# Work split among the engines at the end of the tail stage: scale, affine and store of the last normalised half

A Trainium2 kernel in raw Bass, reviewed for correctness before it was run.

## The reference

~~~python
import math
import jax, jax.numpy as jnp
from jax import lax
import numpy as np
D_MODEL = 1024
BATCH = 1
SEQ = 256
DEPTH = 1
DEC_BATCH = 1
DEC_SEQ = 1024
PAST_LEN = 128
GRID_W = 64
RW_HEAD = 64
RW_HEADS = D_MODEL // RW_HEAD
RW_WIDTH = RW_HEADS * RW_HEAD
W_RANK = 64
A_RANK = 64
G_RANK = 128
DECAY_SCALE = math.exp(-0.5)
GN_EPS = 64e-5
ATT_HEAD = 128
ATT_Q_HEADS = D_MODEL // ATT_HEAD
ATT_KV_HEADS = 2
ATT_GROUP = ATT_Q_HEADS // ATT_KV_HEADS
ATT_Q = ATT_Q_HEADS * ATT_HEAD
ATT_KV = ATT_KV_HEADS * ATT_HEAD
Q_BLOCK = 128
ROPE_THETA = 10000.0
RMS_EPS = 1e-6
N_BRANCH = 2
D_FF = 4 * D_MODEL
LN_EPS = 1e-5
ALPHA = (2 * DEPTH) ** 0.25
BETA = (8 * DEPTH) ** -0.25
RW_SPLIT = [RW_WIDTH, RW_WIDTH, RW_WIDTH, 2 * W_RANK, 2 * A_RANK, G_RANK]
RW_COLS = sum(RW_SPLIT)
IN_SPLIT = [RW_COLS, ATT_Q, ATT_KV, ATT_KV, N_BRANCH * D_MODEL]
IN_COLS = sum(IN_SPLIT)
kernel_name = 'hybrid_rwkv7_axial_gqa_encoder'
def _offsets(sizes):
    out, acc = [], 0
    for s in sizes[:-1]:
        acc += s
        out.append(acc)
    return out
def _layernorm(x, g, b, eps):
    xf = x.astype(jnp.float32)
    mu = jnp.mean(xf, axis=-1, keepdims=True)
    var = jnp.mean(jnp.square(xf - mu), axis=-1, keepdims=True)
    return ((xf - mu) * lax.rsqrt(var + eps) * g + b).astype(x.dtype)
def _rmsnorm(x, g):
    xf = x.astype(jnp.float32)
    return (xf * lax.rsqrt(jnp.mean(xf * xf, axis=-1, keepdims=True) + RMS_EPS) * g).astype(x.dtype)
def _wkv_scan(r, w, kh, ak, v, kt, reverse):
    T, B, H, N = r.shape
    def step(S, inp):
        r_t, w_t, kh_t, ak_t, v_t, kt_t = inp
        sk = jnp.einsum('bhvk,bhk->bhv', S, kh_t)
        S = S * w_t[:, :, None, :] - sk[..., None] * ak_t[:, :, None, :] + v_t[..., None] * kt_t[:, :, None, :]
        return S, jnp.einsum('bhvk,bhk->bhv', S, r_t)
    S0 = jnp.zeros((B, H, N, N), jnp.float32)
    _, o = lax.scan(step, S0, (r, w, kh, ak, v, kt), reverse=reverse)
    return o
def _rwkv7_branch(z, mu_prev, mu_next, w0, w_up, a0, a_up, g_up, k_k, k_a, r_k, gn_g, gn_b):
    B, T, _ = z.shape
    H, N, C = RW_HEADS, RW_HEAD, RW_WIDTH
    f32 = jnp.float32
    z_prev = jnp.pad(z[:, :-1], ((0, 0), (1, 0), (0, 0)))
    z_next = jnp.pad(z[:, 1:], ((0, 0), (0, 1), (0, 0)))
    z = z + mu_prev * (z_prev - z) + mu_next * (z_next - z)
    r, k, v, wd, ad, gd = jnp.split(z, _offsets(RW_SPLIT), axis=-1)
    w_log = w0 + jnp.einsum('btdr,drc->btdc', jnp.tanh(wd.reshape(B, T, 2, W_RANK)), w_up)
    decay = jnp.exp(-DECAY_SCALE * jax.nn.sigmoid(w_log.astype(f32)))
    a = jax.nn.sigmoid((a0 + jnp.einsum('btdr,drc->btdc', ad.reshape(B, T, 2, A_RANK), a_up)).astype(f32))
    g = jnp.einsum('btr,rc->btc', jax.nn.sigmoid(gd), g_up)
    kf = k.astype(f32)
    kappa = (kf * k_k).reshape(B, T, 1, H, N)
    kappa_hat = kappa / jnp.maximum(jnp.sqrt(jnp.sum(kappa * kappa, axis=-1, keepdims=True)), 1e-12)
    k_tilde = (kf[:, :, None, :] * (1.0 + (a - 1.0) * k_a)).reshape(B, T, 2, H, N)
    ak = a.reshape(B, T, 2, H, N) * kappa_hat
    decay = decay.reshape(B, T, 2, H, N)
    r_h = r.astype(f32).reshape(B, T, H, N)
    v_h = v.astype(f32).reshape(B, T, H, N)
    tm = lambda u: jnp.moveaxis(u, 1, 0)
    r_t, v_t, kh_t = tm(r_h), tm(v_h), tm(kappa_hat[:, :, 0])
    o_f = _wkv_scan(r_t, tm(decay[:, :, 0]), kh_t, tm(ak[:, :, 0]), v_t, tm(k_tilde[:, :, 0]), False)
    o_b = _wkv_scan(r_t, tm(decay[:, :, 1]), kh_t, tm(ak[:, :, 1]), v_t, tm(k_tilde[:, :, 1]), True)
    o = jnp.moveaxis(o_f + o_b, 0, 1)
    o = _layernorm(o, gn_g.reshape(H, N), gn_b.reshape(H, N), GN_EPS)
    bonus = jnp.sum(r_h * jnp.sum(k_tilde, axis=2) * r_k.reshape(H, N), axis=-1, keepdims=True) * v_h
    return ((o + bonus).reshape(B, T, C) * g).astype(z.dtype)
def _axial_rope(T):
    rows = T // GRID_W
    row = jnp.repeat(jnp.arange(rows, dtype=jnp.float32), GRID_W)
    col = jnp.tile(jnp.arange(GRID_W, dtype=jnp.float32), rows)
    half = ATT_HEAD // 2
    inv = ROPE_THETA ** (-jnp.arange(0, half, 2, dtype=jnp.float32) / half)
    ang = jnp.stack([row[:, None] * inv, col[:, None] * inv], axis=1)
    ang = jnp.broadcast_to(ang[:, :, None, :], (T, 2, 2, half // 2)).reshape(T, ATT_HEAD)
    return jnp.cos(ang), jnp.sin(ang)
def _apply_rope(x, cos, sin):
    xs = x.reshape(x.shape[:-1] + (2, 2, ATT_HEAD // 4))
    rot = jnp.stack([-xs[..., 1, :], xs[..., 0, :]], axis=-2).reshape(x.shape)
    return (x * cos[None, :, None, :] + rot * sin[None, :, None, :]).astype(x.dtype)
def _attention_branch(q, k, v, q_norm, k_norm):
    B, T, _ = q.shape
    q = _rmsnorm(q.reshape(B, T, ATT_Q_HEADS, ATT_HEAD), q_norm)
    k = _rmsnorm(k.reshape(B, T, ATT_KV_HEADS, ATT_HEAD), k_norm)
    v = v.reshape(B, T, ATT_KV_HEADS, ATT_HEAD)
    cos, sin = _axial_rope(T)
    q = _apply_rope(q, cos, sin)
    k = _apply_rope(k, cos, sin)
    qb = q.reshape(B, T // Q_BLOCK, Q_BLOCK, ATT_KV_HEADS, ATT_GROUP, ATT_HEAD)
    qb = jnp.moveaxis(qb, 1, 0)
    scale = ATT_HEAD ** -0.5
    def block(qi):
        s = jnp.einsum('bqhgd,bkhd->bhgqk', qi, k).astype(jnp.float32) * scale
        p = jax.nn.softmax(s, axis=-1).astype(v.dtype)
        return jnp.einsum('bhgqk,bkhd->bqhgd', p, v)
    o = lax.map(block, qb)
    return jnp.moveaxis(o, 0, 1).reshape(B, T, ATT_Q)
def _encoder_layer(x, w_in, rw_mu_prev, rw_mu_next, rw_w0, rw_w_up, rw_a0, rw_a_up, rw_g_up,
                   rw_k_k, rw_k_a, rw_r_k, rw_gn_g, rw_gn_b, q_norm, k_norm,
                   w_proj_rwkv, w_proj_attn, w_out, ln1_g, ln1_b, w_ff1, w_ff2, ln2_g, ln2_b):
    B, T, D = x.shape
    z = jnp.einsum('btd,dc->btc', x, w_in)
    z_rw, q, k, v, gate_logits = jnp.split(z, _offsets(IN_SPLIT), axis=-1)
    o_rw = _rwkv7_branch(z_rw, rw_mu_prev, rw_mu_next, rw_w0, rw_w_up, rw_a0, rw_a_up, rw_g_up,
                         rw_k_k, rw_k_a, rw_r_k, rw_gn_g, rw_gn_b)
    o_att = _attention_branch(q, k, v, q_norm, k_norm)
    gates = jax.nn.sigmoid(gate_logits.astype(jnp.float32)).astype(x.dtype).reshape(B, T, N_BRANCH, D)
    merged = (gates[:, :, 0] * jnp.einsum('btc,cd->btd', o_rw, w_proj_rwkv)
              + gates[:, :, 1] * jnp.einsum('btc,cd->btd', o_att, w_proj_attn))
    mix = jnp.einsum('btd,de->bte', merged, w_out)
    h = _layernorm(ALPHA * x + mix, ln1_g, ln1_b, LN_EPS)
    ff = jnp.einsum('btf,fd->btd', jnp.square(jax.nn.relu(jnp.einsum('btd,df->btf', h, w_ff1))), w_ff2)
    return _layernorm(ALPHA * h + ff, ln2_g, ln2_b, LN_EPS)
def _trunk(x, params):
    h = x
    for l in range(DEPTH):
        h = _encoder_layer(h, *[p[l] for p in params])
    return h
def setup_inputs(seed: int = 0) -> dict:
    key = jax.random.key(seed)
    ks = iter(jax.random.split(key, 40))
    f32 = jnp.float32
    def nrm(shape, scale):
        return jax.random.normal(next(ks), shape, f32) * scale
    def unif(shape, lo, hi):
        return jax.random.uniform(next(ks), shape, f32, lo, hi)
    L, C, D = DEPTH, RW_WIDTH, D_MODEL
    return {
        'x_prompt': nrm((BATCH, SEQ, D), 1.0),
        'x_sample': nrm((DEC_BATCH, DEC_SEQ, D), 1.0),
        'w_in': nrm((L, D, IN_COLS), D ** -0.5),
        'rw_mu_prev': unif((L, RW_COLS), 0.0, 0.5),
        'rw_mu_next': unif((L, RW_COLS), 0.0, 0.5),
        'rw_w0': nrm((L, 2, C), 0.5) - 1.0,
        'rw_w_up': nrm((L, 2, W_RANK, C), 0.5 * W_RANK ** -0.5),
        'rw_a0': nrm((L, 2, C), 0.5),
        'rw_a_up': nrm((L, 2, A_RANK, C), 0.5 * A_RANK ** -0.5),
        'rw_g_up': nrm((L, G_RANK, C), G_RANK ** -0.5),
        'rw_k_k': 0.85 + nrm((L, C), 0.1),
        'rw_k_a': 1.0 + nrm((L, C), 0.1),
        'rw_r_k': nrm((L, C), 0.1),
        'rw_gn_g': 1.0 + nrm((L, C), 0.1),
        'rw_gn_b': nrm((L, C), 0.01),
        'q_norm': 1.0 + nrm((L, ATT_HEAD), 0.1),
        'k_norm': 1.0 + nrm((L, ATT_HEAD), 0.1),
        'w_proj_rwkv': nrm((L, C, D), BETA * C ** -0.5),
        'w_proj_attn': nrm((L, ATT_Q, D), BETA * ATT_Q ** -0.5),
        'w_out': nrm((L, D, D), BETA * D ** -0.5),
        'ln1_g': 1.0 + nrm((L, D), 0.1),
        'ln1_b': nrm((L, D), 0.01),
        'w_ff1': nrm((L, D, D_FF), BETA * D ** -0.5),
        'w_ff2': nrm((L, D_FF, D), BETA * D_FF ** -0.5),
        'ln2_g': 1.0 + nrm((L, D), 0.1),
        'ln2_b': nrm((L, D), 0.01),
    }
def reference(x_prompt, x_sample, w_in, rw_mu_prev, rw_mu_next, rw_w0, rw_w_up, rw_a0, rw_a_up,
              rw_g_up, rw_k_k, rw_k_a, rw_r_k, rw_gn_g, rw_gn_b, q_norm, k_norm,
              w_proj_rwkv, w_proj_attn, w_out, ln1_g, ln1_b, w_ff1, w_ff2, ln2_g, ln2_b):
    params = (w_in, rw_mu_prev, rw_mu_next, rw_w0, rw_w_up, rw_a0, rw_a_up, rw_g_up,
              rw_k_k, rw_k_a, rw_r_k, rw_gn_g, rw_gn_b, q_norm, k_norm,
              w_proj_rwkv, w_proj_attn, w_out, ln1_g, ln1_b, w_ff1, w_ff2, ln2_g, ln2_b)
    y_prompt = _trunk(x_prompt, params)
    y_sample = _trunk(x_sample, params)
    return (y_prompt, y_sample)
_drawn_inputs = setup_inputs
def setup_inputs(seed=0):
    import zlib
    import numpy as np
    out = dict(_drawn_inputs(seed))
    spreads = {}
    factors = {'rw_w0': 2.805,
     'rw_w_up': 8.0,
     'rw_a0': 2.978,
     'rw_a_up': 4.452,
     'rw_k_k': 22.137,
     'rw_k_a': 4.955,
     'rw_gn_g': 6.171,
     'rw_gn_b': 64.0,
     'q_norm': 8.0,
     'k_norm': 8.0,
     'w_proj_attn': 3.366,
     'ln1_b': 5.453,
     'ln2_b': 5.646}
    for name, (base, spread) in spreads.items():
        noise = np.random.default_rng([zlib.crc32(name.encode()), seed]).standard_normal(out[name].shape)
        drawn = base * np.exp(spread * noise) if base else spread * noise
        out[name] = __import__('jax').numpy.asarray(drawn.astype(out[name].dtype))
    for name, factor in factors.items():
        out[name] = (out[name] * factor).astype(out[name].dtype)
    return out
~~~

## The kernel before

This version passed the check below.

Parts that the change does not touch are left out, as marked.

~~~python
import math
from contextlib import ExitStack
import concourse.bass as bass
from concourse import mybir
F32 = mybir.dt.float32
ALU = mybir.AluOpType
ACT = mybir.ActivationFunctionType
AX = mybir.AxisListType
D = 1024
KT = D // 128
SEQ_S, SEQ_P = 1024, 256
T = SEQ_S + SEQ_P
SPANS = [(0, 512), (512, 512), (1024, 256)]
PAIRS = 8
CH = 64
GT = 4 * CH
NCH = T // CH
DECAY_SCALE = math.exp(-0.5)
GN_EPS, RMS_EPS, LN_EPS = 64e-5, 1e-6, 1e-5
ALPHA = 2 ** 0.25
QH, KVH, HD = 8, 2, 128
ATT_SCALE = HD ** -0.5
FFN = 8
B_R, B_K, B_V, B_LOW, B_Q, B_AK, B_AV, B_GATE = 0, 8, 16, 24, 27, 35, 37, 39
C_ID, C_PERM, C_ONES, C_BONES = 0, 128, 256, 384
C_MSK = 512
C_STR = C_MSK + 256
C_SEL = C_STR + 32
C_EPS = C_SEL + 2
C_ID64 = C_EPS + 4
C_CEN = C_ID64 + 64
NCONST = C_CEN + 64
(P_MP, P_MN, P_W0, P_A0, P_KK, P_KA, P_RK, P_GG, P_GB) = (0, 3, 6, 8, 10, 11, 12, 13, 14)
P_OM, P_OKA = 15, 18
NPAIR = 15
G_MP, G_MN, G_QK, G_L1G, G_L1B, G_L2G, G_L2B = 0, 3, 6, 16, 24, 32, 40
NGLOB = 48
G_OM = 48
# ... lines 39 to 64 left out
class Stage:
# ... lines 66 to 73 left out
    def sb(self, name, *shape):
        return self.ctx.enter_context(self.nc.sbuf_tensor(f"{self.tag}_{name}", list(shape), F32))
    def psum(self):
        return self.ctx.enter_context(self.nc.psum_tensor(f"{self.tag}_ps", [128, 8, 512], F32))
    def sem(self, name):
        self.used.append(self.nc.alloc_semaphore(f"{self.tag}_{name}"))
# ... lines 80 to 86 left out
class Late:
    def __init__(self, nc):
        def sem(name):
            return nc.alloc_semaphore(f"late_{name}")
# ... lines 91 to 108 left out
def attention_stage(nc, hbm, xT, cst, glob, w, ahead, late):
    with Stage(nc, "at", late.passed) as st:
        NH = QH + KVH
        HEADS = (*range(QH, NH), *range(QH))
# ... lines 113 to 134 left out
        NG = QH + KVH
        TILES = [(h, 128 * i, 0, SEQ_S) for h in range(QH) for i in range(8)]
        TILES += [(h, SEQ_S + 128 * i, SEQ_S, SEQ_P) for h in range(QH) for i in range(2)]
        NT = len(TILES)
        PARTS = 4
# ... lines 140 to 158 left out
        def _(sp):
# ... lines 160 to 168 left out
            sp.dma_start(cst[:, :], hbm["consts"]).then_inc(c_ready, 16)
            sp.dma_start(glob[:, 0:NGLOB], hbm["glob"]).then_inc(c_ready, 16)
            sp.dma_start(cos[:, :], hbm["cos"]).then_inc(tab_ready, 16)
            sp.dma_start(sin[:, :], hbm["sin"]).then_inc(tab_ready, 16)
# ... lines 173 to 354 left out
        def _(dve):
# ... lines 356 to 363 left out
            dve.wait_ge(c_ready, 32)
            ch.then(dve.tensor_tensor(glob[:, G_OM:G_OM + 3], glob[:, G_MP:G_MP + 3], glob[:, G_MN:G_MN + 3], ALU.add))
            ch.then(dve.tensor_scalar(glob[:, G_OM:G_OM + 3], glob[:, G_OM:G_OM + 3], -1.0, 1.0, ALU.mult, ALU.add))
            for i in range(NH):
                dve.wait_ge(z_ready, i + 1)
                dve.wait_ge(sq_done, i + 1)
                gcol = G_QK + (HEADS[i] >= QH)
                if i >= 2:
                    dve.wait_ge(head_done, i - 1)
                dve.tensor_scalar(zq[i % 2][:, :], set_of(ps, z_bank(i)), glob[:, gcol:gcol + 1], None, ALU.mult).then_inc(zq_done, 1)
                if i == 0:
                    dve.wait_ge(tab_ready, 32)
# ... lines 376 to 424 left out
def scaled_stage(nc, hbm, xT, cst, glob, low, pv, ring, ahead, late):
    with Stage(nc, "ra", late.passed) as st:
        HC = NCH // 2
# ... lines 428 to 435 left out
        P = [st.sb(f"P{d}", 128, NCH, CH + 1) for d in range(2)]
        Q = [st.sb(f"Q{d}", 128, NCH, CH + 1) for d in range(2)]
# ... lines 438 to 440 left out
        KH, R = 2 * CH, 3 * CH
# ... lines 442 to 454 left out
        USES = {6: ("w0", "w1", "w2", "L", "a0", "a1", "a2", "ss0", "ss2"), 7: ("w0", "w1", "w2", "a0", "a1", "a2", "ss1")}
# ... lines 456 to 640 left out
        def _(act):
# ... lines 642 to 671 left out
            for c in range(2):
                act.wait_ge(lz_ready, c + 1)
                act.activation(low[c][:, :], set_of(ps, 3 * c), ACT.Copy, scale=glob[:, G_OM + c:G_OM + c + 1]).then_inc(l_own, 1)
                if c == 0:
                    act.wait_ge(l_mixed, 1)
# ... lines 677 to 732 left out
        def _(dve):
# ... lines 734 to 741 left out
            for c in range(2):
                dve.wait_ge(l_own, c + 1)
                shift_mix(dve, ch, low[c], set_of(ps, 3 * c), glob[:, G_MP + c:G_MP + c + 1], glob[:, G_MN + c:G_MN + c + 1])
                dve.sem_inc(l_mixed, 1)
            def mix(p, c, x, parts):
# ... lines 747 to 763 left out
            def products(p, d):
# ... lines 765 to 770 left out
                for hf in range(2):
# ... lines 772 to 777 left out
                    for h in range(2):
                        rows = slice(64 * h, 64 * h + 64)
                        for x, c in ((ak, CH * h), (kt[d], CH - CH * h)):
                            dve.tensor_tensor(out[rows, :, c:c + CH], chunks(x, hf)[rows], dec[rows], ALU.mult).then_inc(ub_done, 1)
                    dve.tensor_tensor(out[:, :, KH:KH + CH], chunks(kh, hf), excl(P[0], hf) if d == 0 else incl(Q[1], hf),
                                      ALU.mult).then_inc(ub_done, 1)
# ... lines 784 to 829 left out
UCOLS = 8 * 6 * CH
POOL_COLS = 3 * UCOLS
# ... lines 832 to 841 left out
def gate_stage(nc, hbm, xT, cst, glob, ring, ahead, pool, ub_ready, late):
    with Stage(nc, "rg", late.passed) as st:
        H, Q, NU = T // 2, T // 4, 14
# ... lines 845 to 872 left out
        BATCH = ((0, 3), (3, 3), (6, 2))
        SLOTS = {}
# ... lines 875 to 882 left out
        ORDER = [piece for s in sorted(SLOTS) for piece in SLOTS[s]]
# ... lines 884 to 1073 left out
        def _(act):
# ... lines 1075 to 1110 left out
            for j in range(3):
                if j == 2:
                    act.wait_ge(z_low, 1)
                    act.activation(low, set_of(ps, 3), ACT.Copy, scale=glob[:, G_OM + 2:G_OM + 3]).then_inc(l_own, 1)
                pieces(j)
            for n in range(NU + 1):
# ... lines 1117 to 1229 left out
        def _(dve):
# ... lines 1231 to 1239 left out
            dve.wait_ge(l_own, 1)
            shift_mix(dve, lc, low, set_of(ps, 3), glob[:, G_MP + 2:G_MP + 3], glob[:, G_MN + 2:G_MN + 3])
            dve.sem_inc(l_mixed, 1)
            for b in range(3):
# ... lines 1244 to 1261 left out
def state_stage(nc, hbm, cst, pv, oR, ring, ahead, pool, ub_ready, xT, oa_ready, late):
    with Stage(nc, "rc", late.passed) as st:
        NSTEP = 2 * NCH
        U = 8
        ub = units_of(pool)
        SC = [st.sb(f"SC{i}", 128, U, 2, 2 * CH) for i in range(2)]
        KTt = [st.sb(f"KT{i}", 128, U, 2, CH) for i in range(2)]
        X = [st.sb(f"X{i}", 128, U, 2, CH) for i in range(2)]
        NF = st.sb("NF", 128, U, CH)
# ... lines 1271 to 1275 left out
        BB, UB, OB, CB = 0, 1, 2, 3
        ALTERNATE = (0, 4, 1, 5, 2, 6, 3, 7)
# ... lines 1278 to 1345 left out
        def _(pe):
            def scores(g, q):
# ... lines 1348 to 1356 left out
                for j in range(2):
                    for h in range(2):
                        rows = slice(64 * h, 64 * h + 64)
                        last = pe.matmul(ps[:, 4 + 2 * (q % 2) + h, 192 * j:192 * j + 192], x[rows, 2 * q + j, CH:3 * CH],
                                         x[rows, 2 * q + j, 3 * CH:6 * CH], start=True, stop=True)
                last.then_inc(sc_ready, 1)
            def values(g, u):
# ... lines 1364 to 1452 left out
        def _(act):
# ... lines 1454 to 1457 left out
            def evict(g):
                for h in range(2):
                    rows = slice(64 * h, 64 * h + 64)
                    act.activation(X[g % 2][rows, :, 1 - h, :], ps[rows, UB, :].rearrange("p (u n) -> p u n", n=CH),
                                   ACT.Copy).then_inc(v_done, 1)
            for q in range(4):
# ... lines 1464 to 1566 left out
def merge_stage(nc, hbm, cst, xT, oR, merged, ring, ahead, oa_ready, pool, hold, wt_ready, sums, late):
    with Stage(nc, "mg", late.passed) as st:
        H, Q, NU = T // 2, T // 4, 16
# ... lines 1570 to 1590 left out
        s_done, t_done, th_done = st.sems("s_done t_done th_done")
        sq_done, var_ready, ln_done, rt_done, scaled, biased, g_ready, normed = st.sems(
            "sq_done var_ready ln_done rt_done scaled biased g_ready normed")
        def phase(n):
            return n // 4
# ... lines 1596 to 1635 left out
        def _(sp):
# ... lines 1637 to 1664 left out
            for n in range(NU):
# ... lines 1666 to 1672 left out
                if n == 7:
                    sp.wait_ge(scaled, KT)
                    rw_gates(9)
                sp.wait_ge(z4, n + 1)
# ... lines 1677 to 1774 left out
        def _(act):
# ... lines 1776 to 1779 left out
            def norm(s):
                var, i = var_of(s), root_of(s)
                if var:
                    m, j = var
                    act.wait_ge(var_ready, 4 * m + j + 1)
                    if m and j == 0:
                        act.wait_ge(scaled, m)
                    act.activation(rt[:, Q * j:Q * j + Q], bank(VAR + j % 2), ACT.Ln, bias=cst[:, C_EPS + 1:C_EPS + 2],
                                   scale=1.0 / CH).then_inc(ln_done, 1)
# ... lines 1789 to 1824 left out
        def _(dve):
# ... lines 1826 to 1884 left out
            def norm(s):
                i, g = scale_of(s), g_of(s)
                if i is not None:
                    x = oR[:, i, :]
                    dve.wait_ge(rt_done, i + 1)
                    if i == 0:
                        dve.wait_ge(low_ready, 48)
                    dve.scalar_tensor_tensor(x, x, pcs[:, i, P_GG:P_GG + 1], rt[:, :], ALU.mult, ALU.mult).then_inc(scaled, 1)
                    dve.wait_ge(scaled, i + 1)
                    dve.wait_ge(bon_ready, 16 * i + 16)
                    dve.scalar_tensor_tensor(x, x, pcs[:, i, P_GB:P_GB + 1], bon[:, :], ALU.add, ALU.add).then_inc(biased, 1)
# ... lines 1896 to 1910 left out
                    join(n - 1, 0, 1, 1, bank(B2), z3, e6, e3, m3, f3)
                norm(7 * n + 1)
                if n:
                    direct(n - 1)
                if n == NU:
                    break
                norm(7 * n + 2)
                if n % 4 == 0 and n:
                    token_sum(f, 4)
                if n % 4 == 2 and n + 2 < NU:
                    if n == 6:
                        dve.wait_ge(normed, 16)
                    if n == 10:
                        dve.wait_ge(normed, 4 * KT)
                    token_sum(f + 1, 1)
                norm(7 * n + 3)
                norm(7 * n + 4)
                if n >= 12:
                    out_sum(n - 11)
                join(n, 0, 0, 0, bank(B1), z2, e1, e2, m2, f2)
                norm(7 * n + 5)
                join(n, 1, 1, 2, first(n), z7, e5, e7, m7, f7)
                norm(7 * n + 6)
                if n % 4 == 3 and n + 1 < NU:
                    if n == 7:
                        dve.wait_ge(normed, 4 * KT)
                    token_sum(f + 1, 2)
def tail_stage(nc, hbm, cst, glob, xT, merged, acc, ring, pool, hold, w_ready, sums, late):
    with Stage(nc, "tl", late.passed) as st:
        H, Q = T // 2, T // 4
        wt = weights_of_tail(pool)
        Th = hold[:, :].rearrange("p (t n) -> p t n", n=Q)
        spare = ring[:, :, :].rearrange("p c n -> p (c n)")
        cp = [spare[:, 3 * Q * i:3 * Q * i + 3 * Q].rearrange("p (c n) -> p c n", n=Q) for i in range(2)]
        tot, rstd = spare[:, 6 * Q:6 * Q + H], pool[:, 8 * D:8 * D + H]
        ps = st.psum()
        z1, z2, z3, z4, z5, z6, z7 = st.sems("z1 z2 z3 z4 z5 z6 z7")
        e1, e2, e3, e4, e5, e6, e7 = st.sems("e1 e2 e3 e4 e5 e6 e7")
        tn_done, end_part = st.sems("tn_done end_part")
        gp_sums, dve_sums, gp_scaled, gp_normed = st.sems("gp_sums dve_sums gp_scaled gp_normed")
        s_done, th_done, tx_done, relu_done, h_done = st.sems("s_done th_done tx_done relu_done h_done")
        tot_part, tot_done, mean_ready, centred, sq_done, sq_summed, var_ready, ln_done, r_done, scaled, normed, stored = st.sems(
            "tot_part tot_done mean_ready centred sq_done sq_summed var_ready ln_done r_done scaled normed stored")
        ones = cst[:, C_ONES:C_ONES + 128]
        NF1 = 2 * FFN
        def kind(n):
            if n < 8:
                return "out", n // 4, n % 4
            if n < 10:
                return "ff1", 0, n - 8
            if n >= LAST:
                return "ff2", NF1 - 1, n - LAST
            g, i = 1 + (n - 10) // 6, (n - 10) % 6
            return ("ff1", g, i) if i < 2 else ("ff2", g - 1, i - 2)
        LAST = 10 + 6 * (NF1 - 1)
        PAIRS_N = LAST + 4
        def first_of(g):
            return 8 if g == 0 else 10 + 6 * (g - 1)
        def ff1_count(n):
            return sum(kind(m)[0] == "ff1" for m in range(8, n))
        def depth(n):
            return 2 if kind(n)[0] == "ff2" else 4
        def half_of(n):
            what, g, _ = kind(n)
            return g if what == "out" else g // FFN
        def hid(g):
            b = 4 * (g % 2)
            return merged[:, b:b + 2, :].rearrange("p k (a n) -> p (k a) n", n=H)
        def hidT(g):
            b = 4 * (g % 2) + 2
            return merged[:, b:b + 2, :].rearrange("p k (a n) -> p (k a) n", n=Q)
        def weight(n, i, j, k):
            d = depth(n)
            at = (2 * i + j) * d * 128 + 128 * k
            return wt[n % 3][:, at:at + 128]
        def weights_of(n, i, j):
            d = depth(n) * 128
            return wt[n % 3][:, (2 * i + j) * d:(2 * i + j) * d + d]
        def wsum(n, s):
# ... lines 1990 to 2012 left out
        def bank(n, b):
            return ps[:, 3 * (n % 2) + b, 0:Q]
        N1H0, N1H1, N2H0, N2H1 = range(4)
        ENDS = (3, 7, first_of(FFN) + 5, PAIRS_N - 1)
        PER = (8, 2, 2)
        def norm_of(n, off, per_pair):
            for q in range(3):
                at = n - ENDS[q] - off[PER[q]]
                if 0 <= at < (8 // PER[q] if per_pair else 1):
                    return q, at * PER[q], PER[q]
            return None
        SUB, ADD, VAR, MUL = {8: 1, 2: 1}, {8: 1, 2: 1}, {8: 2, 2: 6}, {8: 3, 2: 7}
        def rows(q, k):
            y = xT if q < N2H0 else acc
            return y[:, k, H * (q % 2):H * (q % 2) + H]
        def squares(q, k):
            if q == N1H0:
                return acc[:, k // 2, H * (k % 2):H * (k % 2) + H]
            if q == N1H1:
                return acc[:, k, H:T]
            return xT[:, k, H * (q % 2):H * (q % 2) + H]
        def stat():
            return ps[:, 6:8, 0:Q]
        def two(x):
            return x.rearrange("p (a n) -> p a n", n=Q)
        block = st.block()
        @block.sync
        def _(sp):
            def load(n):
                what, g, p = kind(n)
                if what == "ff2":
                    sp.dma_start(wt[n % 3][:, 0:D], hbm["w_ff2"][g % FFN, p]).then_inc(w_ready[n % 3], 16)
                else:
                    src = hbm["w_out"][p] if what == "out" else hbm["w_ff1"][g % FFN, p]
                    sp.dma_start(wt[n % 3][:, :], src).then_inc(w_ready[n % 3], 16)
            def store(q):
                for k in range(KT):
                    sp.wait_ge(normed, 8 * q + k + 1)
                    sp.dma_start(hbm["y"][128 * k:128 * k + 128, H * (q % 2):H * (q % 2) + H], rows(q, k)).then_inc(stored, 16)
            for n in range(PAIRS_N):
                if n + 3 < PAIRS_N:
                    sp.wait_ge(z4, n + 1)
                    load(n + 3)
                if n == ENDS[N2H0] + 13:
                    store(N2H0)
            for k in (0, 1, 2, 6, 3, 4, 7, 5):
                if k < 6:
                    sp.wait_ge(normed, 8 * N2H1 + k + 1)
                else:
                    sp.wait_ge(gp_normed, k - 5)
                sp.dma_start(hbm["y"][128 * k:128 * k + 128, H:T], rows(N2H1, k)).then_inc(stored, 16)
            sp.wait_ge(stored, 16 * 2 * KT)
        @block.tensor
        def _(pe):
            def product(n, b, lhs, rhs, done, fresh):
                d = depth(n)
                for k in range(d):
                    last = pe.matmul(bank(n, b), lhs(k), rhs(k), start=(fresh and k == 0), stop=(k == d - 1), skip_group_check=True)
                last.then_inc(done, 1)
            def s_part(n, s):
                return lambda k: wsum(n, s)[:, 128 * k:128 * k + 128]
            def sums_ready(n, s):
                what, g, _ = kind(n)
                pe.wait_ge(s_done, 4 * n + s)
                if what == "out":
                    after(pe, tn_done, g * s)
                elif what == "ff1":
                    pe.wait_ge(th_done, 4 * (g // FFN) + s)
                else:
                    pe.wait_ge(tx_done, 8 * g + 8)
            def p1(n):
                what, g, _ = kind(n)
                pe.wait_ge(w_ready[n % 3], 16 * (n // 3) + 16)
                if what == "ff1":
                    pe.wait_ge(normed, 8 * (g // FFN) + 8)
                elif what == "ff2":
                    pe.wait_ge(h_done, 8 * g + 8)
                after(pe, e4, n - 1)
                product(n, 0, lambda k: weight(n, 0, 0, k), lambda k: tokens(n, 0, 0, k), z1, True)
            def means(n):
                mean = norm_of(n, SUB, False)
                if mean:
                    q = mean[0]
                    pe.wait_ge(tot_done, q + 1)
                    after(pe, ln_done, q)
                    for j in range(2):
                        last = pe.matmul(ps[:, 6 + j, 0:Q], ones, tot[:, Q * j:Q * j + Q], start=True, stop=True)
                    last.then_inc(mean_ready, 1)
            def variances(n):
                var = norm_of(n, VAR, False)
                if var:
                    q = var[0]
                    pe.wait_ge(sq_summed, 7 * q + 7)
                    pe.wait_ge(centred, 8 * q + 8)
                    for j in range(2):
                        last = pe.matmul(ps[:, 6 + j, 0:Q], ones, squares(q, 0)[:, Q * j:Q * j + Q], start=True, stop=True)
                    last.then_inc(var_ready, 1)
            p1(0)
            for n in range(PAIRS_N):
# ... lines 2112 to 2129 left out
                variances(n)
            pe.wait_ge(tot_done, N2H1 + 1)
            pe.wait_ge(ln_done, N2H1)
            for j in range(2):
                last = pe.matmul(ps[:, 6 + j, 0:Q], ones, tot[:, Q * j:Q * j + Q], start=True, stop=True)
# ... lines 2135 to 2137 left out
            for k in range(0, KT, 2):
                pe.wait_ge((gp_sums, dve_sums)[k // 4], k % 4 // 2 + 1)
                for j in range(2):
                    last = pe.matmul(ps[:, j, 0:Q], ones, squares(N2H1, k)[:, Q * j:Q * j + Q], start=(k == 0), stop=(k == KT - 2))
            last.then_inc(var_ready, 1)
        @block.scalar
        def _(act):
# ... lines 2145 to 2157 left out
            def root(q, source):
                act.wait_ge(var_ready, q + 1)
                if q:
                    act.wait_ge(scaled, 8 * q)
                act.activation(two(rstd[:, :]), source, ACT.Ln, bias=cst[:, C_EPS + 2:C_EPS + 3]).then_inc(ln_done, 1)
                act.wait_ge(ln_done, q + 1)
                act.activation(rstd[:, :], rstd[:, :], ACT.Exp, scale=-0.5).then_inc(r_done, 1)
            def square(q, k):
                act.wait_ge(centred, 8 * q + k + 1)
                act.activation(squares(q, k), rows(q, k), ACT.Square).then_inc(sq_done, 1)
            def affine(q, k):
                g, b = (G_L1G, G_L1B) if q < N2H0 else (G_L2G, G_L2B)
                act.wait_ge(scaled, 8 * q + k + 1)
                act.activation(rows(q, k), rows(q, k), ACT.Identity, bias=glob[:, b + k:b + k + 1],
                               scale=glob[:, g + k:g + k + 1]).then_inc(normed, 1)
            def norm(n):
                sub, var, mul = norm_of(n, SUB, True), norm_of(n, VAR, False), norm_of(n, MUL, True)
                if sub:
                    for k in range(sub[1], sub[1] + sub[2]):
                        square(sub[0], k)
                if var:
                    root(var[0], stat())
                if mul:
                    for k in range(mul[1], mul[1] + mul[2]):
                        affine(mul[0], k)
            for n in range(PAIRS_N):
                if kind(n)[0] == "ff1":
                    square_relu(n, 0, 0, e2)
                    copy(n, 0, 1, z6, e6)
                    copy(n, 0, 2, z7, e7)
                if n + 1 < PAIRS_N and kind(n + 1)[0] == "ff1":
                    copy(n + 1, 0, 0, z1, e1)
                if kind(n)[0] == "ff1":
                    square_relu(n, 1, 1, e5)
                    square_relu(n, 0, 1, e3)
                    square_relu(n, 1, 0, z4)
                norm(n)
            for k in range(KT):
                square(N2H1, k)
            root(N2H1, ps[:, 0:2, 0:Q])
            for k in range(6):
                affine(N2H1, k)
        @block.gpsimd
        def _(gp):
            def other_half(which):
                b = lambda i, j: merged[:, 4 * i:4 * i + 4, H + Q * j:H + Q * j + Q]
                t = lambda t: out_sums(1)[:, 4 * (t - 1):4 * t, :]
                if which == 1:
                    gp.tensor_tensor(t(1), b(0, 1), b(0, 0), ALU.subtract).then_inc(tn_done, 1)
                elif which == 2:
                    gp.wait_ge(tn_done, 1)
                    gp.tensor_tensor(t(2), b(1, 1), t(1), ALU.subtract).then_inc(tn_done, 1)
                elif which == 3:
                    gp.tensor_tensor(t(3), b(1, 1), b(0, 1), ALU.subtract).then_inc(tn_done, 1)
                else:
                    gp.wait_ge(tn_done, 2)
                    gp.tensor_tensor(t(4), b(1, 0), t(2), ALU.subtract).then_inc(tn_done, 1)
            def totals(n):
                for q in range(4):
                    p = n - (ENDS[q] - 3)
                    if 0 <= p < (3 if q == N2H1 else 4):
                        for e in (e2, e3, e4, e7):
                            gp.wait_ge(e, n + 1)
                        if p == 0:
                            after(gp, mean_ready, q)
                            gp.tensor_tensor(tot[:, :], rows(q, 0), rows(q, 4), ALU.add).then_inc(tot_part, 1)
                        else:
                            for i in range(2):
                                gp.wait_ge(tot_part, 6 * q + 2 * p - 1 + i)
                                gp.tensor_tensor(tot[:, :], tot[:, :], rows(q, p + 4 * i), ALU.add).then_inc(
                                    tot_done if p == 3 and i else tot_part, 1)
            def sum_squares(q, k):
                gp.wait_ge(sq_done, 8 * q + k + 1)
                if k:
                    after(gp, sq_summed, 7 * q + k - 1)
                    gp.tensor_tensor(squares(q, 0), squares(q, 0), squares(q, k), ALU.add).then_inc(sq_summed, 1)
            def scale(q, k):
                gp.wait_ge(r_done, q + 1)
                gp.tensor_tensor(rows(q, k), rows(q, k), rstd[:, :], ALU.mult).then_inc(scaled, 1)
            gp.wait_ge(s_done, 8)
            for which in (1, 2, 3, 4):
                other_half(which)
            for n in range(PAIRS_N):
                add, mul = norm_of(n, ADD, True), norm_of(n, MUL, True)
                if add:
                    for k in range(add[1], add[1] + add[2]):
                        sum_squares(add[0], k)
                if mul:
                    for k in range(mul[1], mul[1] + mul[2]):
                        scale(mul[0], k)
                totals(n)
            for k in (0, 2):
                gp.wait_ge(sq_done, 8 * N2H1 + k + 2)
                gp.tensor_tensor(squares(N2H1, k), squares(N2H1, k), squares(N2H1, k + 1), ALU.add).then_inc(gp_sums, 1)
            gp.wait_ge(r_done, N2H1 + 1)
            for k in (6, 7):
                gp.wait_ge(centred, 8 * N2H1 + k + 1)
                gp.tensor_tensor(rows(N2H1, k), rows(N2H1, k), rstd[:, :], ALU.mult).then_inc(gp_scaled, 1)
                gp.wait_ge(gp_scaled, k - 5)
                gp.tensor_scalar(rows(N2H1, k), rows(N2H1, k), glob[:, G_L2G + k:G_L2G + k + 1], glob[:, G_L2B + k:G_L2B + k + 1],
                                 ALU.mult, ALU.add).then_inc(gp_normed, 1)
        @block.vector
        def _(dve):
            def add_weights(n, which):
                a = lambda i, j: weights_of(n, i, j)
                if which == 1:
                    dve.wait_ge(w_ready[n % 3], 16 * (n // 3) + 16)
                    dve.tensor_tensor(wsum(n, 1), a(1, 0), a(1, 1), ALU.add).then_inc(s_done, 1)
                elif which == 2:
                    dve.wait_ge(s_done, 4 * n + 1)
                    dve.tensor_tensor(wsum(n, 2), wsum(n, 1), a(0, 0), ALU.subtract).then_inc(s_done, 1)
                elif which == 3:
                    dve.tensor_tensor(wsum(n, 3), a(0, 0), a(1, 0), ALU.subtract).then_inc(s_done, 1)
                else:
                    dve.wait_ge(s_done, 4 * n + 2)
                    dve.tensor_tensor(wsum(n, 4), a(0, 1), wsum(n, 2), ALU.subtract).then_inc(s_done, 1)
            def add_tokens(b, t, done, base, which):
                if which == 1:
                    dve.tensor_tensor(t(1), b(0, 1), b(0, 0), ALU.subtract).then_inc(done, 1)
                elif which == 2:
                    dve.wait_ge(done, base + 1)
                    dve.tensor_tensor(t(2), b(1, 1), t(1), ALU.subtract).then_inc(done, 1)
                elif which == 3:
                    dve.tensor_tensor(t(3), b(1, 1), b(0, 1), ALU.subtract).then_inc(done, 1)
                else:
                    dve.wait_ge(done, base + 2)
                    dve.tensor_tensor(t(4), b(1, 0), t(2), ALU.subtract).then_inc(done, 1)
            def wide_sums(src, half, dst, done, base, which):
                add_tokens(lambda i, j: src[:, 4 * i:4 * i + 4, H * half + Q * j:H * half + Q * j + Q],
                           lambda t: dst[:, 4 * (t - 1):4 * t, :], done, base, which)
            def hidden_sums(n):
                _, g, p = kind(n)
                base = 4 * ff1_count(n)
                dve.wait_ge(h_done, base + 4)
                for which in (1, 2, 3, 4):
                    add_tokens(lambda i, j: hidden(n, i, j), lambda t: hidT(g)[:, 2 * (t - 1) + p, :], tx_done, base, which)
            def gather(n, i, j, b, ready, done, first, before=None):
                what, g, p = kind(n)
                y = quarter(n, i, j)
                dve.wait_ge(ready, n + 1)
# ... lines 2298 to 2308 left out
            def last_total(k, j, ready, done):
                n, t = PAIRS_N - 1, tot[:, Q * j:Q * j + Q]
                if k == 3:
                    dve.wait_ge(tot_part, 6 * N2H1 + 5)
                else:
                    dve.wait_ge(end_part, (1, 2)[j])
                dve.wait_ge(ready, n + 1)
                dve.tensor_tensor(t, t, rows(N2H1, k)[:, Q * j:Q * j + Q], ALU.add).then_inc(done, 1)
            def centre(q, k):
                dve.wait_ge(mean_ready, q + 1)
                dve.tensor_tensor(two(rows(q, k)), two(rows(q, k)), stat(), ALU.subtract).then_inc(centred, 1)
            def scale(q, k):
                dve.wait_ge(r_done, q + 1)
                dve.tensor_tensor(rows(q, k), rows(q, k), rstd[:, :], ALU.mult).then_inc(scaled, 1)
            def centres(n, part):
                sub = norm_of(n, SUB, True)
# ... lines 2325 to 2337 left out
            for n in range(PAIRS_N):
# ... lines 2339 to 2347 left out
                    dve.wait_ge(z6, n + 1)
                    add_weights(n + 1, 1)
                    add_weights(n + 1, 2)
                if acc_kind:
                    gather(n, 1, 1, 2, z5, e5, True)
                    hidden_inputs(n, 1)
                    gather(n, 1, 1, 0, z7, e7, False, e5)
                else:
                    join(n, 1, 1, 2, 2, z5, e7, e5)
                if n + 1 < PAIRS_N and kind(n + 1)[0] != "ff1":
                    gather(n + 1, 0, 0, 0, z1, e1, True)
                if n + 1 < PAIRS_N:
                    add_weights(n + 1, 3)
                    add_weights(n + 1, 4)
                hidden_inputs(n, 2)
                if acc_kind:
                    gather(n, 0, 1, 2, z3, e3, False, e6)
                else:
                    join(n, 0, 1, 2, 1, z3, e6, e3)
                if n == PAIRS_N - 1:
                    last_total(3, 0, e2, end_part)
                    last_total(3, 1, e3, end_part)
                    last_total(7, 1, e7, tot_part)
                hidden_inputs(n, 3)
                centres(n, 0)
                if acc_kind:
                    gather(n, 1, 0, 0, z4, e4, True)
                if n == PAIRS_N - 1:
                    dve.wait_ge(tot_part, 6 * N2H1 + 6)
                    last_total(7, 0, e4, tot_done)
                if n >= 9 and kind(n - 1)[0] == "ff1":
                    hidden_sums(n - 1)
                hidden_inputs(n, 4)
                centres(n, 1)
            for k in range(KT):
                centre(N2H1, k)
            for k in (4, 6):
                dve.wait_ge(sq_done, 8 * N2H1 + k + 2)
                dve.tensor_tensor(squares(N2H1, k), squares(N2H1, k), squares(N2H1, k + 1), ALU.add).then_inc(dve_sums, 1)
            for k in range(6):
                scale(N2H1, k)
def encoder_layer(nc, hbm):
    for name, shape in (("o_att", [128, KT, T]), ("vrow", [T, KVH * HD]), ("gates", [2 * KT, 128, T]), ("gd", [128, T]), ("bon", [PAIRS, 128, T]),
                        ("ub", [PAIRS, 2, 128, NCH, 5 * CH]), ("ld", [PAIRS, 128, 2 * NCH * 32]),
                        ("nb", [PAIRS, 2, 128, NCH * 32]), ("rb", [PAIRS, 2, 128, NCH * 32])):
        hbm[name] = nc.dram_tensor(name, shape, F32).ap()
    with ExitStack() as ctx:
        def sb(name, *shape):
            return ctx.enter_context(nc.sbuf_tensor(name, list(shape), F32))
        xT = sb("xT", 128, KT, T)
        cst = sb("cst", 128, NCONST)
        glob = sb("glob", 128, NGLOB + 3)
        ring = sb("ring", 128, 3, D)
        ahead = [nc.alloc_semaphore(f"ahead{i}") for i in range(3)]
        ub_ready = [nc.alloc_semaphore(f"ub_ready{i}") for i in range(3)]
        wt_ready = [nc.alloc_semaphore(f"wt_ready{i}") for i in range(3)]
        oa_ready = nc.alloc_semaphore("oa_ready")
        late = Late(nc)
        attention_stage(nc, hbm, xT, cst, glob, ring, ahead, late)
        with ExitStack() as a:
            pv = a.enter_context(nc.sbuf_tensor("pv", [128, 2 * PAIRS * NCH], F32))
            with ExitStack() as b:
                low = [b.enter_context(nc.sbuf_tensor(f"low{i}", [128, T], F32)) for i in range(2)]
                scaled_stage(nc, hbm, xT, cst, glob, low, pv, ring, ahead, late)
            pool = a.enter_context(nc.sbuf_tensor("pool", [128, POOL_COLS], F32))
            gate_stage(nc, hbm, cst=cst, xT=xT, glob=glob, ring=ring, ahead=ahead, pool=pool, ub_ready=ub_ready, late=late)
            oR = a.enter_context(nc.sbuf_tensor("oR", [128, KT, T], F32))
            state_stage(nc, hbm, cst, pv, oR, ring, ahead, pool, ub_ready, xT, oa_ready, late)
            merged = a.enter_context(nc.sbuf_tensor("merged", [128, KT, T], F32))
            hold = a.enter_context(nc.sbuf_tensor("hold", [128, 4 * T], F32))
            sums = [first_sums_of(pool), a.enter_context(nc.sbuf_tensor("sums1", [128, 2 * D], F32))]
            merge_stage(nc, hbm, cst, xT, oR, merged, ring, ahead, oa_ready, pool, hold, wt_ready, sums, late)
            tail_stage(nc, hbm, cst, glob, xT, merged, oR, ring, pool, hold, wt_ready, sums, late)
        nc.clear_and_free_semaphores([*ahead, *ub_ready, *wt_ready, oa_ready, *late.all] + [s for used in late.passed for s in used])
        nc.all_engine_barrier()
def constants():
    import numpy as np
    c = np.zeros((128, NCONST), np.float32)
    p = np.arange(128)
    c[:, C_ID:C_ID + 128] = np.eye(128)
    for i in range(128):
# ... lines 2429 to 2458 left out
def lay_out(inp):
# ... lines 2460 to 2483 left out
    low0 = 3 * PAIRS
    a["glob"] = np.concatenate([mp[:, low0:], mn[:, low0:], cols(g["q_norm"]), cols(g["k_norm"]), np.zeros((128, 8), np.float32)] +
                               [cols(g[n]) for n in ("ln1_g", "ln1_b", "ln2_g", "ln2_b")], axis=1)
    per = [mp[:, c * PAIRS:(c + 1) * PAIRS] for c in range(3)] + [mn[:, c * PAIRS:(c + 1) * PAIRS] for c in range(3)]
# ... lines 2488 to 2493 left out
def kernel(**inputs):
# ... lines 2495 to 2499 left out
    hbm = {name: nc.dram_tensor(f"in_{name}", a.shape, mybir.dt.from_np(a.dtype), kind="ExternalInput").ap()
           for name, a in arrays.items()}
    hbm["y"] = nc.dram_tensor("out_y", (D, T), F32, kind="ExternalOutput").ap()
# ... lines 2503 to 2507 left out
~~~

## The change

The last half of the second layer norm (`N2H1`) used to hand row blocks 6 and 7 to GpSimd, which scaled them, applied gain and bias, and signalled `gp_normed`. The new version moves that work to the faster engines. The vector engine scales all eight blocks, the scalar engine applies gain and bias to blocks 0 to 6, and the vector engine finishes block 7 itself with one two-scalar `tensor_scalar`. The stores then go out in block order, with the last one waiting on a new semaphore, `last_normed`.

~~~diff
--- before.py
+++ after.py
@@ -1946,9 +1946,9 @@
         ps = st.psum()
         z1, z2, z3, z4, z5, z6, z7 = st.sems("z1 z2 z3 z4 z5 z6 z7")
         e1, e2, e3, e4, e5, e6, e7 = st.sems("e1 e2 e3 e4 e5 e6 e7")
         tn_done, end_part = st.sems("tn_done end_part")
-        gp_sums, dve_sums, gp_scaled, gp_normed = st.sems("gp_sums dve_sums gp_scaled gp_normed")
+        gp_sums, dve_sums, last_normed = st.sems("gp_sums dve_sums last_normed")
         s_done, th_done, tx_done, relu_done, h_done = st.sems("s_done th_done tx_done relu_done h_done")
         tot_part, tot_done, mean_ready, centred, sq_done, sq_summed, var_ready, ln_done, r_done, scaled, normed, stored = st.sems(
             "tot_part tot_done mean_ready centred sq_done sq_summed var_ready ln_done r_done scaled normed stored")
         ones = cst[:, C_ONES:C_ONES + 128]
@@ -2054,13 +2054,13 @@
                     sp.wait_ge(z4, n + 1)
                     load(n + 3)
                 if n == ENDS[N2H0] + 13:
                     store(N2H0)
-            for k in (0, 1, 2, 6, 3, 4, 7, 5):
-                if k < 6:
+            for k in range(KT):
+                if k < KT - 1:
                     sp.wait_ge(normed, 8 * N2H1 + k + 1)
                 else:
-                    sp.wait_ge(gp_normed, k - 5)
+                    sp.wait_ge(last_normed, 1)
                 sp.dma_start(hbm["y"][128 * k:128 * k + 128, H:T], rows(N2H1, k)).then_inc(stored, 16)
             sp.wait_ge(stored, 16 * 2 * KT)
         @block.tensor
         def _(pe):
@@ -2194,9 +2194,9 @@
                 norm(n)
             for k in range(KT):
                 square(N2H1, k)
             root(N2H1, ps[:, 0:2, 0:Q])
-            for k in range(6):
+            for k in range(KT - 1):
                 affine(N2H1, k)
         @block.gpsimd
         def _(gp):
             def other_half(which):
@@ -2248,15 +2248,8 @@
                 totals(n)
             for k in (0, 2):
                 gp.wait_ge(sq_done, 8 * N2H1 + k + 2)
                 gp.tensor_tensor(squares(N2H1, k), squares(N2H1, k), squares(N2H1, k + 1), ALU.add).then_inc(gp_sums, 1)
-            gp.wait_ge(r_done, N2H1 + 1)
-            for k in (6, 7):
-                gp.wait_ge(centred, 8 * N2H1 + k + 1)
-                gp.tensor_tensor(rows(N2H1, k), rows(N2H1, k), rstd[:, :], ALU.mult).then_inc(gp_scaled, 1)
-                gp.wait_ge(gp_scaled, k - 5)
-                gp.tensor_scalar(rows(N2H1, k), rows(N2H1, k), glob[:, G_L2G + k:G_L2G + k + 1], glob[:, G_L2B + k:G_L2B + k + 1],
-                                 ALU.mult, ALU.add).then_inc(gp_normed, 1)
         @block.vector
         def _(dve):
             def add_weights(n, which):
                 a = lambda i, j: weights_of(n, i, j)
@@ -2383,10 +2376,14 @@
                 centre(N2H1, k)
             for k in (4, 6):
                 dve.wait_ge(sq_done, 8 * N2H1 + k + 2)
                 dve.tensor_tensor(squares(N2H1, k), squares(N2H1, k), squares(N2H1, k + 1), ALU.add).then_inc(dve_sums, 1)
-            for k in range(6):
+            for k in range(KT):
                 scale(N2H1, k)
+            k = KT - 1
+            dve.wait_ge(scaled, 8 * N2H1 + KT)
+            dve.tensor_scalar(rows(N2H1, k), rows(N2H1, k), glob[:, G_L2G + k:G_L2G + k + 1], glob[:, G_L2B + k:G_L2B + k + 1],
+                              ALU.mult, ALU.add).then_inc(last_normed, 1)
 def encoder_layer(nc, hbm):
     for name, shape in (("o_att", [128, KT, T]), ("vrow", [T, KVH * HD]), ("gates", [2 * KT, 128, T]), ("gd", [128, T]), ("bon", [PAIRS, 128, T]),
                         ("ub", [PAIRS, 2, 128, NCH, 5 * CH]), ("ld", [PAIRS, 128, 2 * NCH * 32]),
                         ("nb", [PAIRS, 2, 128, NCH * 32]), ("rb", [PAIRS, 2, 128, NCH * 32])):
~~~

## The check

The check is the build for the chip, then a run in the instruction-level simulator with its race detector on. The run must end, and the outputs must be finite and agree with the reference within bounds. The ways it can end:

A. it passes
B. a data race: two accesses to the same memory (SBUF, PSUM or DRAM) that nothing orders, a PSUM bank conflict among them
C. a semaphore race: a wait that different increments can meet, or an increment or clear that is not ordered with a wait and can change what the wait sees
D. deadlock or hang: instructions wait on each other for ever, whether the build finds the cycle, the simulator stops, or the run times out
E. NaN or inf turns up in an output or on the way
F. wrong values: finite, but they differ from the reference by more than the check allows
G. a read of memory that was never written or still holds another tile's data, or an access out of bounds
H. the build refuses the kernel: no space, an operand or instruction that the hardware rules do not allow, or a check of the builder such as low-precision accumulation
I. the chip stops the program with an error

## The review, before the run

Constants: `N2H1` = 3, `KT` = 8, H = 640. `rows(3, k)` is `acc[:, k, 640:1280]` and `squares(3, k)` lies in `xT`, so the two do not overlap.

**`scaled`, the place of least trust, because two engines increment it.** GpSimd's `scale(q, k)` is reached only through `norm_of`, which loops `for q in range(3)`, so it adds 24. The vector engine now adds 8 instead of 6, for a total of 32. No vector increment can stand in for a GpSimd one. Vector `scale(3, k)` waits `r_done >= 4`, and that increment comes from `root(3)`, which first runs `act.wait_ge(scaled, 8 * q)` = 24. The waits in `affine(3, k)` are then 25 to 31, each met by one known vector instruction. The new `dve.wait_ge(scaled, 8 * N2H1 + KT)` is 32, which is met only when the scale of block 7 has completed. This wait also orders the read-after-write on the same engine between `scale(3, 7)` and the in-place `tensor_scalar`. The vector engine needs such a wait even within its own queue (Trainium skill, VectorE page).

**`normed`.** The scalar engine adds 8 for each of the three earlier halves and now 7 for the last, which makes 31. The sync engine's largest wait is 24 + 6 + 1 = 31, for k = 6. No shown wait asks for 32, and the total was 30 before.

**`last_normed`.** There is one increment, by the final vector instruction, and one wait for 1. Block 7 is read by its DMA only after that.

**`stored`.** Eight DMAs come from `store(N2H0)` and eight from the final loop, giving 16 × 16 = 256. The final wait is `16 * 2 * KT` = 256. Store order does not matter, since each DMA writes its own rows of `y`.

**Write after read on blocks 6 and 7.** The vector engine now overwrites blocks that GpSimd used to overwrite.
- The scalar engine's `square(3, 6)` and `square(3, 7)` read them. The vector engine waits `sq_done >= 24 + 6 + 2 = 32` before its k = 6 sum, ahead of every `scale`.
- `centre(3, k)` wrote them on the vector engine. Each square waited for `centred`, so `sq_done` 32 covers those writes too.
- GpSimd's `totals` reads block 6 at p = 2. That read increments `tot_part`, which the unchanged chain through `tot_done` and `mean_ready` puts before `centre`.

**`rstd`.** The scalar engine rewrites it in `root(3)` after `scaled >= 24`, so GpSimd's earlier reads are over. All eight vector reads follow `r_done >= 4`.

**Block 7 between engines.** `affine` stops at k = 6 (`range(KT - 1)`), so the scalar engine does not touch block 7 after squaring it.

**Deadlock.** GpSimd ends after its two `gp_sums` increments. The vector engine issues both `dve_sums` before it waits for `r_done`. The tensor engine needs those sums for `var_ready`, the scalar engine then gives `r_done`, and scale, affine and store follow without a cycle.

**Names and counts.** `st.sems("gp_sums dve_sums last_normed")` gives three semaphores to three names. Every shown use of `gp_scaled` and `gp_normed` is removed. One semaphore fewer is allocated.

**Semaphore clearing.** GpSimd finishes earlier than before. The old version also had it finish before the last stores completed, so clearing did not depend on its final instructions. The last increments of `scaled`, `normed` and `last_normed` are each covered by a wait.

**Operand rules.** The `tensor_scalar` takes two fp32 `[128, 1]` scalars, columns 39 and 47 of a 51-column `glob`. The two scalars share a dtype, as required. All operands start at partition 0 in SBUF. Output and input are the identical pattern, so a two-port mode does no harm. `glob` was loaded by DMA long before, and the vector engine waited `c_ready` 32 in the first stage.

**Numerics.** Block 7 gets the same gain-then-bias formula in fp32 that GpSimd applied. Block 6 gets it from the scalar engine's Identity, as blocks 0 to 5 already did.

**PSUM.** The new instructions touch none.

Chances: A 96%, B 1%, C 1%, D 0.5%, E 0.2%, F 0.5%, G 0.2%, H 0.5%, I 0.1%.
Forecast: A.

## The result

The version passed the check. It also gave the right result on a Trainium2 chip.

## Why

The version before the change passed the check, so the question is what the moved work of the last half needs. `N2H1` is 3, `KT` is 8 and each half has 640 columns. The after version passed in the simulator and gave the right result on the chip. The small slips below were not run; what they would do is read from the code.

**`scaled`, incremented by two engines.** GpSimd's `scale` goes through `norm_of`, which stops at `for q in range(3)`, so it adds 24. The vector engine's `for k in range(KT)` adds 8, for a total of 32. The vector increments come only after `dve.wait_ge(r_done, q + 1)`, which is 4. The scalar engine gives the fourth `r_done` after `act.wait_ge(scaled, 8 * q)`, which is 24. So the values 25 to 32 each belong to one vector instruction. Had the vector loop kept `range(6)`, the total would be 30 and `affine` of block 6, which waits for 31, would wait for ever.

**Block 7 on one queue.** `scale(3, 7)` writes the block and the final `dve.tensor_scalar` reads it. Between them stands `dve.wait_ge(scaled, 8 * N2H1 + KT)`, a wait for 32, which only the completion of that scale can meet. The Trainium skill's VectorE page says that queue order alone does not make a read after a write safe on this engine. A wait for 31 would be met by block 6, and the read of block 7 would be unordered.

**One owner for block 7.** The scalar engine's loop is `range(KT - 1)`, so `affine` covers blocks 0 to 6. With `range(KT)` it would also wait for 32 and rewrite block 7 in place beside the vector instruction, with nothing between the two.

**Earlier users of blocks 6 and 7.**
- `square` reads each block after the wait on `centred`. The vector engine waits for `sq_done` of 24 + 6 + 2 = 32 before its last sum, so all eight squares, and the centrings before them, are complete before any `scale`.
- GpSimd's `totals` reads block 6 at p = 2. It gives 23 `tot_part` increments by then, 18 from the three earlier halves and 5 from this one. `last_total` waits for `6 * N2H1 + 5` = 23, ahead of the `tot_done` that leads to the last mean.

**Stores.** The scalar engine brings `normed` to 24 + 7 = 31, and the store of block 6 waits for 24 + 6 + 1 = 31. Block 7 waits for `last_normed`, which has one increment. Had `affine` kept `range(6)`, `normed` would end at 30 and the store of block 6 would hang. `stored` gets 16 DMAs of 16, which is the 256 of the last wait.

**No cycle.** In the vector queue the two `dve_sums` stand before every shown wait for `r_done`. In GpSimd's queue the two `gp_sums` are the last instructions. In the lines shown, the tensor engine's last variance waits for those four, and the scalar engine's root follows from it.

**Values.** Block 7 keeps the gain-then-bias formula with columns 39 and 47 of `glob`. Block 6 now takes the scalar engine's Identity form, as blocks 0 to 5 did before. The final `tensor_scalar` writes exactly the elements of its tensor input.

The evidence does not settle whether the new split is faster, since no times are shown. The code that closes a stage is left out, so what orders the clearing of its semaphores rests on the pass and not on a line.

## On a chip

A simulator pass leaves open real engine timing. For a vector instruction that reads what the one before it wrote, the Trainium skill's VectorE page reports stale reads on trn2 when no semaphore stands between. Here the wait for 32 on `scaled` covers that place, which rests on the code, and the run on the chip gave the right result.

## The review in hindsight

The review was right. The step that decided it was the count on `scaled`: it found that `norm_of` confines GpSimd to the first three halves, and that `act.wait_ge(scaled, 8 * q)` puts all 24 of those increments before any vector increment. That made a semaphore with two writers safe by a line of code. The counts of 31 for `normed` and 32 for `sq_done` closed the hang and the overwrite of blocks 6 and 7.

There is one weak step. On clearing, it wrote that the old version had GpSimd finish before the last stores, "so clearing did not depend on its final instructions". An engine finishing early in the old version does not prove what the clearing waits for. The sentence after it, that the last increments of `scaled`, `normed` and `last_normed` are each covered by a wait, is the better support. The code that ends a stage is left out, so the review could not have closed this fully.

## What to carry to other kernels

When work moves from one engine to another, recount every semaphore on both sides: the total it now reaches, the largest wait on it, and, where two engines increment it and different increments could meet a wait, the line that keeps their increments apart. Check that each loop bound was changed on all engines together, so that every block has exactly one owner at each step. A step that moves onto the vector engine when that engine made its input still needs a wait for that input's completion or an explicit drain, because on trn2 the vector queue's order does not give it.
